# A change to a kernel

A Trainium2 kernel in raw Bass for eight cores. Each change is traced through the code before it is run; then its result is given, and at the end why.

## The inputs

From the reference program:

~~~python
D_MODEL = 1024
BATCH = 8
SEQ = 2048
DEPTH = 1
DEC_BATCH = 128
DEC_SEQ = 1
PAST_LEN = 16384
PAGE_SIZE = 128
D_CONV = D_MODEL
CONV_WIDTH = 31
D_POOL = D_MODEL
POOL_WINDOWS = (2, 4, 8, 16)
POOL_GROUPS = len(POOL_WINDOWS)
POOL_GW = D_POOL // POOL_GROUPS
POOL_MAX = 16
D_FF = ((8 * D_MODEL // 3 + 127) // 128) * 128
N_MOD = 9
D_IN = 2 * D_CONV + D_POOL + 2 * D_MODEL
DN_ALPHA = (2.0 * DEPTH) ** 0.25
DN_BETA = (8.0 * DEPTH) ** -0.25
FFN_RES = 0.5
LN_EPS = 1e-5
kernel_name = "gated_conv_pool_macaron_decoder_step"
def setup_inputs(seed: int = 0) -> dict:
    key = jax.random.key(seed)
    ks = jax.random.split(key, 32)
    f32 = jnp.float32
    def nrm(k, shape, scale):
        return jax.random.normal(k, shape, f32) * scale
    def gain(k, shape):
        return 1.0 + 0.05 * jax.random.normal(k, shape, f32)
    L = DEPTH
    return {
        "x_prompt": nrm(ks[0], (BATCH, SEQ, D_MODEL), 1.0),
        "x_sample": nrm(ks[1], (DEC_BATCH, DEC_SEQ, D_MODEL), 1.0),
        "state_conv": nrm(ks[2], (L, DEC_BATCH, CONV_WIDTH - 1, D_CONV), 0.5),
        "state_pool": nrm(ks[3], (L, DEC_BATCH, POOL_MAX - 1, D_POOL), 1.0),
        "c_prompt": nrm(ks[4], (BATCH, D_MODEL), 1.0),
        "c_sample": nrm(ks[5], (DEC_BATCH, D_MODEL), 1.0),
        "w_ada": nrm(ks[6], (L, D_MODEL, N_MOD * D_MODEL), 0.5 * D_MODEL ** -0.5),
        "b_ada": nrm(ks[7], (L, N_MOD * D_MODEL), 0.01),
        "ffn1_w_in": nrm(ks[8], (L, D_MODEL, 2 * D_FF), D_MODEL ** -0.5),
        "ffn1_w_out": nrm(ks[9], (L, D_FF, D_MODEL), DN_BETA * D_FF ** -0.5),
        "ln1_g": gain(ks[10], (L, D_MODEL)),
        "ln1_b": nrm(ks[11], (L, D_MODEL), 0.02),
        "w_in": nrm(ks[12], (L, D_MODEL, D_IN), D_MODEL ** -0.5),
        "conv_w": nrm(ks[13], (L, CONV_WIDTH, D_CONV), CONV_WIDTH ** -0.5),
        "conv_b": nrm(ks[14], (L, D_CONV), 0.02),
        "conv_ln_g": gain(ks[15], (L, D_CONV)),
        "conv_ln_b": nrm(ks[16], (L, D_CONV), 0.02),
        "w_conv_out": nrm(ks[17], (L, D_CONV, D_MODEL), D_CONV ** -0.5),
        "pool_w": nrm(ks[18], (L, POOL_GROUPS, POOL_GW, POOL_GW), POOL_GW ** -0.5),
        "pool_scale": 1.0 + 0.1 * jax.random.normal(ks[19], (L, D_POOL), f32),
        "w_pool_out": nrm(ks[20], (L, D_POOL, D_MODEL), D_POOL ** -0.5),
        "w_out": nrm(ks[21], (L, D_MODEL, D_MODEL), DN_BETA * D_MODEL ** -0.5),
        "ln2_g": gain(ks[22], (L, D_MODEL)),
        "ln2_b": nrm(ks[23], (L, D_MODEL), 0.02),
        "ffn2_w_in": nrm(ks[24], (L, D_MODEL, 2 * D_FF), D_MODEL ** -0.5),
        "ffn2_w_out": nrm(ks[25], (L, D_FF, D_MODEL), DN_BETA * D_FF ** -0.5),
        "ln3_g": gain(ks[26], (L, D_MODEL)),
        "ln3_b": nrm(ks[27], (L, D_MODEL), 0.02),
    }
~~~

## The kernel

This version passes the check below. Parts that the changes do not touch are left out, as marked.

~~~python
import numpy as np
from contextlib import ExitStack
import concourse.bass as bass
import concourse.mybir as mybir
from concourse.bass_utils import run_bass_kernel_spmd
F32 = mybir.dt.float32
BF16 = mybir.dt.bfloat16
AF = mybir.ActivationFunctionType
ALU = mybir.AluOpType
AX = mybir.AxisListType
D = 1024
KC = 8
DFF = 2816
FC = 22
NP = 1024
# ... lines 16 to 22 left out
NQ = 4
NM = 256
NG = 32
ND = 9
GHAL = 8
# ... lines 28 to 37 left out
        self.W = w
# ... lines 39 to 42 left out
GA = Grp("a", 1044, 348)
# ... lines 44 to 50 left out
        self.met = {}
    def mark(self, *keys, step=1):
        self.n += step
        for k in keys:
            self.at[k] = self.n
        return self.sem, step
    def wait_ge(self, e, key):
        v = self.known.get(key, 0) if not self.known else self.known[key]
        if self.met.get(id(e), 0) < v:
            self.met[id(e)] = v
            e.wait_ge(self.sem, v)
# ... lines 62 to 64 left out
def emit(tables):
# ... lines 66 to 96 left out
    npp_d = dout("npp", [128, KC * NQ * UH])
    gls_d = dout("gls_o", [128, KC * SW])
    ups_d = dout("ups_o", [128, KC * SW])
    ncs_d = dout("ncs", [SW, 29, D])
    nps_d = dout("nps", [SW, 14, D])
    xr_d = {(n, i): dscr("xr%d%s" % (i, n), [KC, 128, g.W], F32)
            for n, g in (("a", GA), ("b", GB)) for i in (1, 2)}
    wp_dr = dscr("wp_dr", [2, 128, SLOT], BF16)
    tp_dr = dscr("tp_dr", [NG, 128, 36 * 32], BF16)
    es = ExitStack()
    with es:
        def sb(name, shape, dt=F32):
            return es.enter_context(nc.sbuf_tensor(name, list(shape), dt))
        ones_bf = sb("ones_bf", [128, 128], BF16)
        bones = sb("bones_sb", [128, 128], BF16)
        mask = sb("mask_sb", [128, 32, 4], BF16)
        cwv = sb("cwv", [128, NG, 36], BF16)
        cpv = sb("cpv", [128, 3, NG])
        pT = sb("pT", [128, 80])
        baT = sb("baT", [128, 72])
        cws = sb("cws", [128, KC, 31])
        modT = sb("modT", [128, 72, 17])
        cin = sb("cin", [128, KC, 17])
        cT = sb("cT", [128, KC, 17], BF16)
        invc = sb("invc_sb", [128, 4, 4, 4])
        epsT = sb("epsT", [128, 2])
        h_t = {"a": sb("hA", [128, KC, GA.W], BF16), "b": sb("hB", [128, KC, GB.W], BF16)}
        VB = sb("VB", [128, KC * GA.W])
        VS = sb("VS", [128, NG * (GHAL + NM)], BF16)
        ring = sb("ring", [128, NSLOT, SLOT], BF16)
        scr = [sb("scr0", [128, GA.W]), sb("scr1", [128, GA.W])]
        XS = sb("XS", [128, 3, GA.W])
        mean_sb = sb("mean_sb", [128, GA.W])
        rstd_sb = sb("rstd_sb", [128, GA.W])
        R = sb("R", [128, 22976], BF16)
        poolw = sb("poolw", [128, 4, 2, 256], BF16)
        ghalo = sb("ghalo", [128, NG, GHAL], BF16)
        uhalo = sb("uhalo", [128, KC, NQ, UH])
        gls = sb("gls", [128, KC, SW])
        ups = sb("ups", [128, KC, SW])
        ctx = sb("ctx", [128, KC, SW])
        mpv = sb("mpv", [128, KC, SW])
        csb = sb("csb", [128, KC, SW])
        sbf = sb("sbf", [128, KC, 2, SW], BF16)
        ncp_sb = sb("ncp_sb", [128, KC, NQ, 8])
        ts = sb("ts", [128, 6, SW])
        ps = es.enter_context(nc.psum_tensor("ps", [128, 8, 512], F32))
        def hid(g, j):
# ... lines 145 to 151 stand in the diff
        tst = VS[:, 0:7 * 1152].rearrange("p (s n) -> p s n", n=1152)
        conv = VB[:, 0:8192].rearrange("p (g n) -> p g n", n=NM)
        sqc = [scr[i // 2][:, (i % 2) * 512:(i % 2) * 512 + 512] for i in range(4)]
        xs_bf = XS[:, :, :].rearrange("p s n -> p (s n)").bitcast(BF16)
        toep = [xs_bf[:, i * 1152:(i + 1) * 1152] for i in range(5)] + [
            poolw[:, :, :, :].rearrange("p a b n -> p (a b n)")[:, 0:1152], cwv[:, :, :].rearrange("p g n -> p (g n)")]
        XV = VB[:, :].rearrange("p (c n) -> p c n", n=GA.W)
        hpre = R[:, 14616:14616 + 8352].rearrange("p (c n) -> p c n", n=GA.W)
        shb = cin[:, :, :].rearrange("p c t -> p (c t)").bitcast(BF16)[:, 0:KC * 17].rearrange("p (c t) -> p c t", t=17)
        pre = [XS[:, i, :] for i in range(3)] + [mean_sb[:, :], rstd_sb[:, :]] + [
            R[:, 8352 + 2088 * i:8352 + 2088 * i + 2088].bitcast(F32) for i in range(3)]
        s1, s2 = mean_sb[:, 0:512], rstd_sb[:, 0:512]
        cms, crs = mean_sb[:, 512:512 + NM], rstd_sb[:, 512:512 + NM]
        rflat = ring[:, :, :].rearrange("p s n -> p (s n)")
        hflat = h_t["a"][:, :, :].rearrange("p c n -> p (c n)")
        tsqv = VS[:, 2816:2816 + KC * 192].rearrange("p (c n) -> p c n", n=192)
        kn = lambda a, n: a.rearrange("p (k n) -> p k n", n=n)
        mslot = [poolw[:, :, :, :].rearrange("p a b n -> p (a b n)").bitcast(F32), mean_sb[:, 0:NP], rstd_sb[:, 0:NP]]
        def wsums(base):
            return [{i: kn(base[:, (i - 1) * 1024:i * 1024], 256) for i in (1, 2, 3, 4)},
                    {1: kn(base[:, 4176:5200], 256), 4: kn(base[:, 5200:6224], 256),
                     2: kn(VS[:, 6264:7288], 256), 3: kn(VS[:, 7288:8312], 256)}]
        wsum = {"f1b": wsums(VS), "f2a": wsums(VS), "f2b": wsums(xs_bf)}
        snap = {"s16": [scr[0][:, 0:522], scr[0][:, 522:1044]], "s167": [scr[1][:, 0:522], scr[1][:, 522:1044]],
                "s1": [poolw[:, :, :, :].rearrange("p a b n -> p (a b n)").bitcast(F32)[:, 0:522],
                         cwv[:, :, :].rearrange("p g n -> p (g n)").bitcast(F32)[:, 0:522]]}
        xsl = XS[:, :, :].rearrange("p s n -> p (s n)")
        class Quad:
            def __init__(self, g, hh, tbufs, other, xb, yb, cb):
                self.H = (NP + SW if g.s else NP) // 2
                self.nh = len(yb)
                self.w = self.H // self.nh
                self.hh, self.xb, self.yb, self.cb = hh, xb, yb, cb
                H, W = self.H, 2 * self.H
                self.W = W
                self.b11, self.b12 = hh[:, 0:4, 0:H], hh[:, 0:4, H:W]
                self.b21, self.b22 = hh[:, 4:8, 0:H], hh[:, 4:8, H:W]
                self.t1, self.t2, self.t4 = [kn(a[:, 0:4 * H], H) for a in tbufs]
                self.t3 = self.b12
                self.first = other[:, 6:8, :].rearrange("p c n -> p (c n)").bitcast(F32)
            def bank(self, banks):
                return ps[:, banks[0]:banks[0] + self.nh, 0:self.w]
            def snap(self, name, u):
                return (self.first if name == "s16" and u == 0 else snap[name][u % 2])[:, 0:self.H]
            def split(self, a):
                return a.rearrange("p (t n) -> p t n", n=self.w)
        thirds = lambda base: [base[:, i * 2088:(i + 1) * 2088] for i in range(3)]
        Q1 = Quad(GB, h_t["b"], [xs_bf[:, 4176:6224], xs_bf[:, 0:2048], xs_bf[:, 2048:4096]], h_t["a"], ([0], [1]), [2], [3])
        QA = Quad(GA, h_t["a"], thirds(xs_bf), h_t["b"], ([0, 1], [2, 3]), [6, 7], [4, 5])
        QB = Quad(GB, h_t["b"], thirds(VS), h_t["a"], ([0], [1]), [2], [3])
        def wblock(v):
            return v[:, 0:4, 0:256], v[:, 4:8, 0:256], v[:, 0:4, 256:512], v[:, 4:8, 256:512]
        def chunk(base, g, c):
            return base[:, c * g.W:(c + 1) * g.W]
        def hp(c):
            return hpre[:, c, :]
        def pb(b, g):
            return ps[:, 3 * b:3 * b + g.nt, 0:g.NB]
        def pbs(b):
            return ps[:, 3 * b + 2, 328:344]
        def P3(ap, g):
            return ap.rearrange("p (t n) -> p t n", n=g.NB)
        def bank(b, g):
            return [(ps[:, 3 * b + i, 0:n], c0, n) for i, (c0, n) in enumerate(g.tiles)]
        def modp(m, c):
            return modT[:, m * 8 + c, 0:1]
        def mods(m, c):
            return modT[:, m * 8 + c, 1:17]
        def pv(name, c):
            i = PV[name] * 8 + c
            return pT[:, i:i + 1]
        def pooled(g, c):
            return pool3[:, c * g.W:(c + 1) * g.W]
# ... lines 225 to 230 stand in the diff
            out = []
            while c0 < c1:
                t, o = divmod(c0, g.NB)
                n = min(c1 - c0, g.NB - o)
                out.append((ps[:, 3 * b + t, o:o + n], c0, n))
                c0 += n
            return out
        def fold_src(half):
            o = FO if half else 0
            return VS[:, o:o + SLOT]
        def fold_dst(n):
            return mean_sb[:, 0:1024].bitcast(BF16)[:, (n % 4) * 512:(n % 4) * 512 + 512]
        sx480 = h_t["b"][:, :, :].rearrange("p c n -> p (c n)")[:, 0:2 * KC * 480].bitcast(F32).rearrange("p (c n) -> p c n", n=480)
        sx240 = VS[:, 0:2 * KC * 240].bitcast(F32).rearrange("p (c n) -> p c n", n=240)
        ADA_AT = {("ma", "b", 2): 11, ("ma", "b", 4): 12, ("ma", "b", 6): 13, ("ma", "a", 0): 14, ("ma", "a", 2): 15,
                  ("mb", "b", 5): 16, ("mb", "a", 1): 17}
        def paced(st, u):
            if u <= DETOUR:
                return 1 if u < (GB if st == "f2a" else GA).nt else 0
            return 2 if u == FC - 1 else 1 - u % 2
        MID_FOLDS = [(), (), (0,), (3,), (6,), (9,), (12,), (15,)]
        FOLDS = [(), (), (1, 2), (4, 5), (7, 8), (10, 11), (13, 14), ()]
        GATE = {2: 0.5 / ALPHA, 5: 0.5 / ALPHA, 8: 0.5 / ALPHA}
        UORD = (6, 0, 4, 2, 7, 1, 5, 3)
        SLAST = {"o1a": "1a", "o1b": "1b", "ma": "2a", "mb": "2b", "o2a": "3a"}
        TPARTS = ((0, 512), (512, 320), (832, 192))
        YSLOTS = [[xsl[:, 0:512], xsl[:, 512:1024]], [xsl[:, 1024:1344], xsl[:, 1344:1664]],
                  [xsl[:, 1664 + 192 * i:1856 + 192 * i] for i in range(7)]]
        signals = {}
        def signal(name):
            if name not in signals:
                signals[name] = Signal(es.enter_context(nc.semaphore(name)), tables.get(name, {}))
            return signals[name]
        P = signal("pe_acc")
        A = signal("act_out")
        V = signal("dve_out")
        def DM(name):
            return signal("d_" + name)
        ring_uses = {}
        ring_known = tables.get("ring_uses", {})
        def rslot(key):
            return ring_known.get(key, 0) % NSLOT
        def wsig(key, h):
            return DM("w%d%d" % (rslot(key), h))
        def wv(key, kn, cw):
            return ring[:, rslot(key), 0:kn * cw].rearrange("p (k n) -> p k n", n=cw)
        def ring_slots(i):
            return [s for s in range(NSLOT) if s * SLOT < (i + 1) * 2816 and i * 2816 < (s + 1) * SLOT]
# ... lines 279 to 302 left out
        def tensor_program(e):
# ... lines 304 to 466 left out
                        p5(u - 1)
                        hook(u - 1)
                        p4(u - 1)
                    if u < FC:
                        p6(u)
                    if u > 0:
                        p3(u - 1)
                    if u < FC:
                        p2(u)
                        p7(u)
            def h_ready(g, ln, k):
                if ln == "0a":
                    (A if k in (1, 4, 6) else V).wait_ge(e, ("h", ln, k))
                else:
                    A.wait_ge(e, ("h", ln, k))
                if g.s:
                    V.wait_ge(e, ("hs", ln, 7 if ln == "0a" else k))
                    V.wait_ge(e, ("hpad", ln))
            def ffn_out(g, st, fin, hook, mid=None):
                for oc in range(KC):
                    key = (st, oc)
                    v = wv(key, FC, 128)
                    take_group(oc % 2, g, V, ("v", st, oc))
                    for k in range(FC):
                        if k % 11 == 0:
                            wsig(key, k // 11).wait_ge(e, key)
                        if oc == 0:
                            V.wait_ge(e, ("hid", fin, k))
                        if mid is not None and k == FC // 2:
                            mid(oc)
                        ins = mmk(bank(oc % 2, g), v[:, k, :], hid(g, k), k, FC)
                        if k == 10:
                            ins.then_inc(*P.mark(("lo", key)))
                    ins.then_inc(*P.mark(("o", st, oc), ("hi", key)))
                    hook(oc)
            def fold_step(n):
                half, c = divmod(n, KC)
                gi, ic = divmod(c, 2)
                src = fold_src(half).rearrange("p (k n) -> p k n", n=512)
                V.wait_ge(e, ("poolw", 2 * gi + 1))
                DM("s_wp%d" % half).wait_ge(e, half)
                take([6 + c % 2], A, ("fold", n))
                e.matmul(ps[:, 6 + c % 2, :], poolw[:, gi, 0, ic * 128:(ic + 1) * 128], src[:, 2 * gi, :],
                         start=True, stop=False)
                e.matmul(ps[:, 6 + c % 2, :], poolw[:, gi, 1, ic * 128:(ic + 1) * 128], src[:, 2 * gi + 1, :],
                         start=False, stop=True).then_inc(*P.mark(("fold", n)))
            def conv_unit(st, u):
                take([6 + u % 2], A, ("csq", st, 2 * u + 1))
                for t in range(2):
                    gi = 2 * u + t
                    DM("tl%d" % (gi % NTOEP)).wait_ge(e, (st, gi))
                    DM("gr%d" % (gi // 4 % 2)).wait_ge(e, (st, gi // 4))
                    V.wait_ge(e, ("ghal", st))
                    for d in range(ND):
                        ins = e.matmul(ps[:, 6 + u % 2, t * NM:(t + 1) * NM], toep[gi % NTOEP][:, d * 128:(d + 1) * 128],
                                       GP[:, gi, GHAL - d:GHAL - d + NM], start=(d == 0), stop=(d == ND - 1))
                ins.then_inc(*P.mark(("conv", st, u)))
            def conv_ln(st):
                V.wait_ge(e, ("cacc", st))
                DM("s_v").wait_ge(e, 0)
                take([6], V, ("cvar", st))
                for t in range(2):
                    ins = e.matmul(ps[:, 6, :], bones[:, :], scb[:, t].rearrange("p a n -> p (a n)"),
                                   start=(t == 0), stop=(t == 1))
                ins.then_inc(*P.mark(("cst", st)))
                yield
                for k in range(NG // 2 + 1):
                    yield
            def sample_conv():
                yield
                V.wait_ge(e, "sbf")
                take([7], V, "sst")
                for c in range(KC):
                    ins = e.matmul(ps[:, 7, 0:32], ones_bf[:, :], sbf[:, c].rearrange("p a n -> p (a n)"),
                                   start=(c == 0), stop=(c == KC - 1))
                ins.then_inc(*P.mark("sst"))
                yield
                yield
            def proj(key, b, g, cc, rhs, before=None, order=None, done=(), free=False):
                v = wv(key, KC, 512)
                order = list(range(KC)) if order is None else list(order)
                for n, k in enumerate(order):
                    wsig(key, k // 4).wait_ge(e, key)
                    if before is not None:
                        before(k)
                    ins = mmk(bank(b, g), v[:, k, cc * 128:(cc + 1) * 128], rhs(k), n, KC)
                    if free and k == 3 and n < KC - 1:
                        ins.then_inc(*P.mark(("lo", key)))
                ins.then_inc(*P.mark(*done, *([("hi", key)] if free else []), *([("lo", key)] if free and order[-1] == 3 else [])))
            def gated(st, g, w_g0, ykey, name, rhs, before, order):
                hh = h_t[g.name]
                for half in range(2):
                    gk, yk = (st, "g%d" % (w_g0 + half)), (st, ykey, half)
                    for cc in range(4):
                        oc = half * 4 + cc
                        take_group(0, g, A, ("tanh", st, name, oc))
                        proj(gk, 0, g, cc, lambda k: hh[:, k, :], done=[("ga", st, name, oc)], free=cc == 3)
                        if oc > 0:
                            bg.step(2)
                        take_group(1, g, V, ("gm", st, name, oc))
                        proj(yk, 1, g, cc, rhs, before, order, [("gy", st, name, oc)], cc == 3)
                        if (st, name, oc) in ADA_AT:
                            ada(ADA_AT[st, name, oc], direct=xs_bf[:, 0:SLOT])
                        bg.step(2 if oc else 3)
            def mixer(st, g, ln):
# ... lines 572 to 584 left out
                for i, c in enumerate(UORD):
# ... lines 586 to 603 left out
                gated(st, g, 8, "po", "b", lambda c: pooled(g, c), pooled_ready, UORD)
                bg.drain()
                gated(st, g, 6, "co", "a", lambda c: chunk(VS, g, c), silu_ready, None)
                for oc in range(KC):
                    take_group(oc % 2, g, V, ("v", st, oc))
                    proj((st, "o", oc // 4), oc % 2, g, oc % 4, lambda c: pooled(g, c),
# ... lines 610 to 677 left out
        def scalar_program(e):
# ... lines 679 to 786 left out
            def conv_ln(st, g):
# ... lines 788 to 796 left out
                for k in range(NG // 2 + 1):
                    u = k - 1
                    if u >= 0:
                        c = u // 2
                        for t in range(2):
                            gi = 2 * u + t
                            V.wait_ge(e, ("cn", st, u))
                            if gi == 0:
# ... lines 805 to 807 left out
                            act(slst[:, c % 4, gi % 4, :], conv[:, gi, :], AF.Silu, ("cs", st, gi),
                                bias=cpv[:, 2, gi:gi + 1], scale=cpv[:, 1, gi:gi + 1])
# ... lines 810 to 835 left out
            def mixer(st, g, behind, other):
# ... lines 837 to 847 left out
                def conv_unit(u):
# ... lines 849 to 859 left out
                    for t in range(2):
                        gi = 2 * u + t
                        pc = ps[:, 6 + u % 2, t * NM:(t + 1) * NM]
                        act(conv[:, gi, :], pc, AF.Identity, ("cv", st, gi), bias=cpv[:, 0, gi:gi + 1])
                        act(sq[:, t * NM:(t + 1) * NM], pc, AF.Square, ("csq", st, gi), bias=cpv[:, 0, gi:gi + 1])
                for i, c in enumerate(UORD):
# ... lines 866 to 868 left out
                    if i >= 2:
                        V.wait_ge(e, ("pl", st, UORD[i - 2]))
# ... lines 871 to 875 left out
                    if g.s:
                        for q in range(NQ):
# ... lines 878 to 992 left out
        def vector_program(e):
# ... lines 994 to 1127 left out
            def sums(g, st, name, oc, r0, n):
# ... lines 1129 to 1131 left out
                for i in range(2):
# ... lines 1133 to 1143 left out
                    last = oc == KC - 1
                    tt(hh[:, i, r0:r0 + n] if last else acc, first, a, ALU.add, ("ls" if i else "la", st, oc),
                       *([("sum", name)] if i and last else []))
# ... lines 1147 to 1194 left out
            def build_toep(gi):
                o = tst[:, gi % 7, :]
                DM("s_w").wait_ge(e, 1)
                if gi >= 7:
                    DM("tw%d" % (gi % 7)).wait_ge(e, gi - 7)
                tt(o.rearrange("p (d c q) -> p d c q", d=ND, q=4), mask[:, :, :].unsqueeze(1).to_broadcast([128, ND, 32, 4]),
                   cwv[:, gi, :].rearrange("p (d q) -> p d q", q=4).unsqueeze(2).to_broadcast([128, ND, 32, 4]),
                   ALU.mult, ("toep", gi))
# ... lines 1203 to 1229 left out
                yield
                b2 = lambda a: a.unsqueeze(1).to_broadcast([128, 2, NM])
                for k in range(NG // 2 + 1):
                    if k < NG // 2:
                        cu = conv[:, 2 * k:2 * k + 2, :]
                        tt(cu, cu, b2(cms), ALU.subtract, ("cc", st, k))
                        A.wait_ge(e, ("crstd", st))
                        V.wait_ge(e, ("cc", st, k))
                        tt(cu, cu, b2(crs), ALU.mult, ("cn", st, k))
                    yield
            def sample_conv():
                stt(csb[:, :, :], gls[:, :, :], 1.0, cws[:, :, 30:31].to_broadcast([128, KC, SW]), ALU.mult, ALU.mult, "sc0")
                V.wait_ge(e, "sc0")
                tt(csb[:, :, :], csb[:, :, :], ctx[:, :, :], ALU.add, "sc1")
                V.wait_ge(e, "sc1")
                cpy(sbf[:, :, 0, :], csb[:, :, :], "sc2")
                tt(sbf[:, :, 1, :], csb[:, :, :], csb[:, :, :], ALU.mult, "sbf")
                yield
                t0, t1 = ts[:, 0, :], ts[:, 1, :]
                so = ps[:, 7, 0:32]
                P.wait_ge(e, "sst")
                cpy(t0, so[:, 0:16], "st0")
                V.wait_ge(e, "st0")
                tt(t1, t0, t0, ALU.mult, "st1")
                V.wait_ge(e, "st1")
                tt(t1, so[:, 16:32], t1, ALU.subtract, "svar", ("sst"))
                yield
                b3 = lambda t: t.unsqueeze(1).to_broadcast([128, KC, SW])
                p3 = lambda nm: pT[:, PV[nm] * 8:PV[nm] * 8 + 8].unsqueeze(2).to_broadcast([128, KC, SW])
                cs = csb[:, :, :]
                V.wait_ge(e, "sbf")
                tt(cs, cs, b3(t0), ALU.subtract, "sc3")
                A.wait_ge(e, "srstd")
                V.wait_ge(e, "sc3")
                tt(cs, cs, b3(t1), ALU.mult, "sc4")
                V.wait_ge(e, "sc4")
                tt(cs, cs, p3("cln_g"), ALU.mult, "sc5")
                V.wait_ge(e, "sc5")
                tt(cs, cs, p3("cln_b"), ALU.add, "scn")
                yield
            def conv_sums(st, u):
                if u == 0:
                    return
                cu = lambda w: conv[:, 2 * w:2 * w + 2, :].rearrange("p t n -> p (t n)")
                l2 = lambda a: a.rearrange("p (t n) -> p t n", t=2)
                last = u == NG // 2 - 1
                A.wait_ge(e, ("csq", st, 2 * u + 1))
                for i, (acc, cur, z0) in enumerate(((s1, cu(u), cu(0)), (s2, sqc[u % 4], sqc[0]))):
                    if u > 1:
                        V.wait_ge(e, ("ca", st, u - 1, i))
                    if last:
                        DM("gr0").wait_ge(e, (st, 6))
                        DM("gr1").wait_ge(e, (st, 7))
                    tt(scb[:, :, i, :] if last else l2(acc), l2(z0 if u == 1 else acc), l2(cur), ALU.add,
                       ("ca", st, u, i), *([("cacc", st)] if last and i else []))
            def pool_sums(st, g, i, c):
                gi = c // 2
                w = POOL_W[gi]
                b = i % 2
                first = st == "ma"
                U, Pp, Q = UPQ[:, 3 * b], UPQ[:, 3 * b + 1], UPQ[:, 3 * b + 2]
# ... lines 1291 to 1296 stand in the diff
                    V.wait_ge(e, "uh0")
                if w == 2:
                    tt(pl4[:, 1:4], U[:, 0:3, UH:UR], U[:, 1:4, UH:UR], ALU.subtract, ("pl0", st, c))
                    tt(pl4[:, 0], U[:, 3, UH - 1:UR - 1], U[:, 0, UH:UR], ALU.subtract, ("pl1", st, c), ("pl", st, c))
                    if first:
                        V.wait_ge(e, ("pl1", st, c))
                        mset(pl4[:, 0, 0:1], 0.0, ("pl", st, c))
                    if g.s:
                        V.wait_ge(e, ("sps", c))
                        tt(pl[:, NP:NP + SW], mpv[:, c, :], ups[:, c, :], ALU.subtract, ("pl", st, c))
                    return
                tt(Pp[:, 1:4, 2:UR], U[:, 1:4, 2:UR], U[:, 0:3, 2:UR], ALU.add, ("p2a", st, c))
                tt(Pp[:, 0, 2:UR], U[:, 0, 2:UR], U[:, 3, 1:UR - 1], ALU.add, ("p2", st, c))
                V.wait_ge(e, ("p2", st, c))
                tt(Q[:, 2:4, 3:UR], Pp[:, 2:4, 3:UR], Pp[:, 0:2, 3:UR], ALU.add, ("p4a", st, c))
                tt(Q[:, 0:2, 3:UR], Pp[:, 0:2, 3:UR], Pp[:, 2:4, 2:UR - 1], ALU.add, ("p4", st, c))
                V.wait_ge(e, ("p4", st, c))
                Sb = Q
                if w >= 8:
                    tt(Pp[:, :, 4:UR], Q[:, :, 4:UR], Q[:, :, 3:UR - 1], ALU.add, ("p8", st, c))
                    V.wait_ge(e, ("p8", st, c))
                    Sb = Pp
                if w >= 16:
                    tt(Q[:, :, UH:UR], Pp[:, :, UH:UR], Pp[:, :, UH - 2:UR - 2], ALU.add, ("p16", st, c))
                    V.wait_ge(e, ("p16", st, c))
                    Sb = Q
                stt(pl4, Sb[:, :, UH:UR], 1.0 / w, U[:, :, UH:UR], ALU.mult, ALU.subtract, ("pl2", st, c), ("pl", st, c))
                if first:
                    t16 = ts[:, 2, :].rearrange("p (q m) -> p q m", q=4)
                    DM("s_k").wait_ge(e, 2)
                    if i > 0:
                        V.wait_ge(e, ("pl", st, UORD[i - 1]))
                    tt(t16, Sb[:, :, UH:UH + 4], invc[:, gi], ALU.mult, ("t16", c))
                    V.wait_ge(e, ("t16", c))
                    V.wait_ge(e, ("pl2", st, c))
                    tt(pl4[:, :, 0:4], t16, U[:, :, UH:UH + 4], ALU.subtract, ("pl", st, c))
                if g.s:
                    V.wait_ge(e, ("sps", c))
                    stt(pl[:, NP:NP + SW], ups[:, c, :], 1.0 / w - 1.0, mpv[:, c, :], ALU.mult, ALU.add, ("pl", st, c))
            def gated(st, g, name):
                for oc in range(KC):
                    if oc > 0:
                        bg.step(2)
                    z = scr[oc % 2][:, 0:g.W]
                    m1 = m1_of(g, oc)
                    A.wait_ge(e, ("tanh", st, name, oc))
                    P.wait_ge(e, ("gy", st, name, oc))
                    if name == "b":
                        if oc >= 5:
                            A.wait_ge(e, ("cs", st, min(NG - 1, (oc + 1) * g.W // NM)))
                        V.wait_ge(e, ("pl", st, UORD[7]))
                        stt(P3(m1, g), P3(z, g), 1.0, pb(1, g), ALU.add, ALU.mult, ("gm", st, name, oc), ("gz", st, name, oc))
                    else:
                        stt(P3(z, g), P3(z, g), 1.0, pb(1, g), ALU.add, ALU.mult, ("gm", st, name, oc))
                        V.wait_ge(e, ("gm", st, name, oc))
                        V.wait_ge(e, ("gm", st, "b", oc))
                        tt(pooled(g, oc), z, m1, ALU.add, ("mg", st, oc), ("gz", st, name, oc))
                        if st == "mb" and 3 <= oc <= 6:
                            if oc == 3:
                                P.wait_ge(e, ("ada", 17))
                                for c in range(KC):
                                    A.wait_ge(e, ("h", "2a", c))
                                    V.wait_ge(e, ("hs", "2a", c))
                                V.wait_ge(e, ("hpad", "2a"))
                            token_sum(QA, "f2a", oc - 2)
                    if (st, name, oc) in ADA_AT:
                        ada(ADA_AT[st, name, oc])
                    bg.step(2 if oc else 3)
            def mixer(st, g, name, xsig):
                if st == "ma":
                    P.wait_ge(e, ("fold", 15))
                    mset(GP[:, :, 0:GHAL], 0.0, ("ghal", st))
                else:
                    P.wait_ge(e, ("gy", "ma", "a", 7))
                    cpy(GP[:, :, 0:GHAL], ghalo[:, :, :], ("ghal", st))
                for c in range(KC):
# ... lines 1373 to 1383 stand in the diff
                           z[:, 0:n1].rearrange("p (t n) -> p t n", n=g.NB), ALU.mult, ("glu0", st, c))
                        tt(s_[:, n1:NP], ps[:, 5, 0:NP - n1], z[:, n1:NP], ALU.mult, ("glus", st, c))
                        tt(gls[:, c, :], pbs(1), z[:, NP:NP + SW], ALU.mult, ("glu", st, c))
                    else:
                        tt(P3(s_, g), pb(1, g), P3(z, g), ALU.mult, ("glus", st, c))
                        tt(ncp_sb[:, c, :, :], pb(1, g).rearrange("p t (q n) -> p (t q) n", n=NM)[:, :, NM - 8:NM],
                           z.rearrange("p (q n) -> p q n", n=NM)[:, :, NM - 8:NM], ALU.mult, ("glu", st, c))
                    bg.step(1)
                bg.drain()
                if st == "ma":
                    for b in range(2):
                        mset(UPQ[:, 3 * b, :, 0:UH], 0.0, "uh0")
                for i, c in enumerate(UORD):
                    pool_sums(st, g, i, c)
                    if i > 0:
                        conv_sums(st, 2 * i - 2)
                        conv_sums(st, 2 * i - 1)
                conv_sums(st, NG // 2 - 2)
                conv_sums(st, NG // 2 - 1)
                if st == "ma":
                    for c in range(KC):
                        DM("gr%d" % (c % 2)).wait_ge(e, (st, c))
                    cpy(ghalo[:, :, :], GP[:, :, NM:NM + GHAL], "ghalo")
                bg.add(conv_ln(st))
                if g.s:
                    bg.add(sample_conv())
                gated(st, g, "b")
                bg.drain()
                gated(st, g, "a")
                for oc in range(KC):
                    DM("xi%d" % (oc % 3)).wait_ge(e, (st, oc))
                    if oc == 0:
                        A.wait_ge(e, ("cs", st, NG - 1))
                        V.wait_ge(e, ("mg", st, 7))
                    resid(g, st, name, oc, 5, XS[:, oc % 3, 0:g.W] if g.s else mslot[oc % 3], False)
                    if st == "mb" and oc == 4:
                        P.wait_ge(e, ("gy", "mb", "a", 7))
                        weight_sum("f2a", 0, 3, 2, 1, 4)
            mset(ones_bf[:, :], 1.0 / D, "ones")
            mset(epsT[:, 0:1], EPS, "eps")
            mset(epsT[:, 1:2], EPS_DN, "eps")
            mset(h_t["a"][:, :, NP + SW:GA.W], 0.0, ("hpad", "0a"))
            DM("s_p").wait_ge(e, 1)
            for m, f in GATE.items():
                tmul(baT[:, m * 8:(m + 1) * 8], baT[:, m * 8:(m + 1) * 8], f, ("ba", m))
            mset(hpre[:, :, NP + SW:GA.W], 0.0, "hprepad")
            ada(2)
            scaled(0, 4)
            ada(3)
            scaled(4, 8)
            keep(0)
            keep(1)
            keep(2)
            ada(0)
            ada(1)
            mod_wait(e, (0, 0), (0, 4))
            A.wait_ge(e, "cT")
            cpy(shb, modT[:, 0:8, :], "shb")
            for c in (0, 2, 3, 5, 7):
                mod_wait(e, (0, c), (1, c))
                DM("s_x%d" % c).wait_ge(e, 0)
                tsc(h_t["a"][:, c, 0:NP], chunk(VB, GA, c)[:, 0:NP], modp(1, c), modp(0, c), ALU.mult, ALU.add, ("h", "0a", c))
            tt(ctx[:, :, :], XV[:, :, NP:NP + SW], modT[:, 8:16, 1:17], ALU.mult, ("hst", "0a"))
            V.wait_ge(e, ("hst", "0a"))
            tt(h_t["a"][:, :, NP:NP + SW], ctx[:, :, :], modT[:, 0:8, 1:17], ALU.add, ("hs", "0a", 7))
            P.wait_ge(e, ("shift", 1))
            p6 = ps[:, 6, 0:136].rearrange("p (i t) -> p i t", t=17)
            cpy(csb[:, :, :], p6[:, :, 1:17], "shift0")
            cpy(mpv[:, :, 0:1], p6[:, :, 0:1], "shift1")
            keep(3)
            def hook_f1a(j):
                if j < 8:
                    finish_early(j - 4)
# ... lines 1457 to 1506 left out
            mset(R[:, 0:FC * GA.W].rearrange("p (j n) -> p j n", n=GA.W)[:, :, NP + SW:GA.W], 0.0, "hidpad")
# ... lines 1508 to 1680 left out
        def sync_program(e):
            bg = Steps()
            def ln(g, name, mod, dst, tiles):
                r0, rn = tiles[0][0], sum(n for _, n in tiles)
                for i in range(len(tiles)):
                    yield
                for k in range(KC + 2):
                    c = k - 1
                    if 0 <= c < KC:
                        v = chunk(VB, g, c)[:, r0:r0 + rn]
                        A.wait_ge(e, ("lnb", name, c))
                        if mod is None:
                            nn = min(rn, (NP + SW if g.s else NP) - r0)
                            e.dma_start(out=dst[c][:, r0:r0 + nn], in_=v[:, 0:nn]).then_inc(*DM("yo%d" % c).mark((name, c), step=16))
                        else:
                            if g.s:
                                pass
                            e.dma_start(out=dst[c], in_=v).then_inc(*DM("xo%d" % c).mark((name, c), step=16))
                    yield
            def feed(st, src, name, n, c):
                if c >= KC:
                    return
                if c >= 3:
                    V.wait_ge(e, ("v", st, c - 3))
                elif st == "o2a":
                    P.wait_ge(e, ("p", "f2a", FC - 1, 3))
                elif st == "ma":
                    P.wait_ge(e, ("ada", 15))
                elif st == "mb":
                    if c == 0:
                        P.wait_ge(e, ("conv", "mb", NG // 2 - 1))
                    else:
                        V.wait_ge(e, ("cn", "mb", NG // 2 - 1))
                if name is not None:
                    DM("xo%d" % c).wait_ge(e, (name, c))
                e.dma_start(out=mslot[c % 3] if st == "mb" else XS[:, c % 3, 0:n], in_=src[c]).then_inc(*DM("xi%d" % (c % 3)).mark((st, c), step=16))
            def tload(st, gi):
                if gi >= NG:
                    return
                if gi >= NTOEP:
                    P.wait_ge(e, ("conv", st, (gi - NTOEP) // 2))
                DM("tw%d" % (gi % 7)).wait_ge(e, gi)
                e.dma_start(out=toep[gi % NTOEP], in_=tp_dr[gi]).then_inc(*DM("tl%d" % (gi % NTOEP)).mark((st, gi), step=16))
            def mixer(st, g, prev, x1):
                P.wait_ge(e, ("fold", 15))
                V.wait_ge(e, ("toep", NG - 1))
                V.wait_ge(e, ("v", prev, 7))
                for c in range(KC):
                    if c > 0:
                        bg.step(1)
                    V.wait_ge(e, ("glus", st, c))
# ... lines 1732 to 1738 stand in the diff
                    bg.step(1)
                bg.drain()
                for u in range(NG // 2):
                    tload(st, 2 * u + NTOEP)
                    tload(st, 2 * u + NTOEP + 1)
                def siluln(c):
                    d_ = chunk(VS, g, c)[:, 0:NP]
                    A.wait_ge(e, ("cs", st, 4 * c + 3))
                    P.wait_ge(e, ("conv", st, NG // 2 - 1))
                    if st == "ma":
                        V.wait_ge(e, "ghalo")
                    for i in range(4):
                        e.dma_start(out=d_[32 * i:32 * i + 32, :].rearrange("c (q m) -> c q m", q=NQ),
                                    in_=slst[:, c % 4, i, :]).then_inc(*DM("sw%d" % (c % 4)).mark((st, c), step=16))
                for c in range(KC):
                    siluln(c)
                for c in range(3):
                    feed(st, x1, prev_ln(st), g.W, c)
                for c in range(3, KC):
                    feed(st, x1, prev_ln(st), g.W, c)
            def prev_ln(st):
                return {"ma": "1a", "mb": "1b"}[st]
            e.dma_start(out=cin[:, :, :], in_=c_all.rearrange("p (c t) -> p c t", t=17)).then_inc(*DM("s_c").mark(0, step=16))
            e.dma_start(out=baT[:, :], in_=ba_d[:, :]).then_inc(*DM("s_p").mark(0, step=16))
            e.dma_start(out=pT[:, :], in_=pv_d[:, :]).then_inc(*DM("s_p").mark(1, step=16))
            for i in range(0, KC, 2):
                e.dma_start(out=chunk(VB, GA, i), in_=x_d["a"][i]).then_inc(*DM("s_x%d" % i).mark(0, step=16))
            e.dma_start(out=cws[:, :, :], in_=cws_d.rearrange("p (c k) -> p c k", k=31)).then_inc(*DM("s_k").mark(0, step=16))
            e.dma_start(out=cpv[:, :, :], in_=cpv_d.rearrange("p (r g) -> p r g", g=NG)).then_inc(*DM("s_k").mark(1, step=16))
            e.dma_start(out=invc[:, :, :, :], in_=invc_d.rearrange("p (g q m) -> p g q m", g=4, q=4)).then_inc(*DM("s_k").mark(2, step=16))
            for gi in range(NG):
                V.wait_ge(e, ("toep", gi))
                if gi == 1:
                    e.dma_start(out=sx480, in_=sconvT.rearrange("c p n -> p c n")).then_inc(*DM("sx480").mark(0, step=16))
                e.dma_start(out=tp_dr[gi], in_=tst[:, gi % 7, :]).then_inc(*DM("tw%d" % (gi % 7)).mark(gi, step=16))
            for c in range(KC):
                if c < 2:
                    V.wait_ge(e, ("fe", 2))
                    A.wait_ge(e, ("fez", 2))
                else:
                    A.wait_ge(e, ("h", "0b", c - 2))
                e.dma_start(out=XS[:, c % 2, 0:GB.W], in_=x_d["b"][c]).then_inc(*DM("xi%d" % (c % 2)).mark(("0b", c), step=16))
                if c == 1:
                    for gi in range(NG - 7, NG):
                        DM("tw%d" % (gi % 7)).wait_ge(e, gi)
                    e.dma_start(out=sx240, in_=spoolT.rearrange("c p n -> p c n")).then_inc(*DM("sx240").mark(0, step=16))
            bg.add(ln(GA, "1a", 3, xr_d["a", 1], GA.tiles))
            for j in range(FC):
                bg.step(1)
# ... lines 1788 to 1886 left out
def make_in_maps(x_prompt, x_sample, state_conv, state_pool, c_prompt, c_sample,
# ... lines 1888 to 1922 left out
    for i in range(8):
        m = dict(shared)
        xg = xp[i].reshape(2, NM, NQ, KC, 128).transpose(0, 3, 4, 2, 1).reshape(2, KC, 128, NP)
# ... lines 1926 to 1939 left out
def kernel(**inputs):
# ... lines 1941 to 1945 left out
    R = res.results
    yp, ys, ncp, npp, ncs, nps = [], [], [], [], [], []
    for i in range(8):
        r = R[i]
        ya, yb = r["y_a"], r["y_b"]
        yg = np.stack([ya[:, :, 0:NP], yb], axis=0).reshape(2, KC, 128, NQ, NM)
        yp.append(yg.transpose(0, 4, 3, 1, 2).reshape(2 * NP, D))
        ys.append(ya[:, :, NP:NP + SW].reshape(D, SW).T[:, None, :])
        t = r["ncp"].reshape(128, KC, NQ, 8).transpose(3, 2, 1, 0).reshape(32, D)
        ncp.append(t[2:])
        t = r["npp"].reshape(128, KC, NQ, UH).transpose(3, 2, 1, 0).reshape(4 * UH, D)
# ... lines 1957 to 1964 left out
~~~

## The check

Each version is built for the chip and then run in the instruction-level simulator with its race detector on. The run must end, and the outputs must be finite and agree with the reference within bounds. A version can fail by a data race, a semaphore race, a deadlock, NaN or inf, wrong values, a read of memory that it has not written, or a refusal by the build. The simulator fills memory that was never written with NaN and refuses most reads of bytes that still belong to an earlier tile.

## Change 1, to the kernel above

~~~diff
--- before.py
+++ after.py
@@ -145,7 +145,6 @@
             return R[:, j * g.W:(j + 1) * g.W]
         pool3 = R[:, 0:8352]
         UPQ = R[:, 8352:8352 + 12576].bitcast(F32).rearrange("p (b q n) -> p b q n", b=6, q=NQ)
-        glst = R[:, 20928:22976].rearrange("p (s n) -> p s n", s=2)
         scb = R[:, 20928:21952].rearrange("p (t a n) -> p t a n", t=2, a=2)
         slst = R[:, 18848:22944].rearrange("p (s g n) -> p s g n", s=4, g=4)
         GP = VS[:, :].rearrange("p (g n) -> p g n", n=GHAL + NM)
@@ -225,6 +224,8 @@
         def lnsum(g, i, r0, n):
             hh = h_t[g.name]
             return hh[:, 2 + 2 * i:4 + 2 * i, :].rearrange("p c n -> p (c n)").bitcast(F32)[:, r0:r0 + n]
+        def staged(c):
+            return R[:, UORD[c] * GA.W:UORD[c] * GA.W + NP]
         def m1_of(g, oc):
             return R[:, 8352 + oc * 2088:8352 + oc * 2088 + 2 * g.W].bitcast(F32) if oc < 5 else chunk(VB, g, oc)
         def pieces(b, g, c0, c1):
@@ -1291,6 +1292,9 @@
                 pl = pooled(g, c)
                 pl4 = pl[:, 0:NP].rearrange("p (q n) -> p q n", n=NM)
                 A.wait_ge(e, ("U", st, i))
+                for n in range(KC):
+                    if UORD[n] in (c, c - 1, c + 1):
+                        DM("gr%d" % (n % 2)).wait_ge(e, (st, n))
                 if i >= 2:
                     V.wait_ge(e, ("pl", st, UORD[i - 2]))
                 if first:
@@ -1373,11 +1377,9 @@
                     if c > 0:
                         bg.step(1)
                     z = scr[c % 2][:, 0:g.W]
-                    s_ = glst[:, c % 2, :]
+                    s_ = staged(c)
                     P.wait_ge(e, ("gl", st, c))
                     A.wait_ge(e, ("z", st, c))
-                    if c >= 2:
-                        DM("gr%d" % (c % 2)).wait_ge(e, (st, c - 2))
                     if g.s:
                         n1 = 2 * g.NB
                         tt(s_[:, 0:n1].rearrange("p (t n) -> p t n", n=g.NB), ps[:, 3:5, 0:g.NB],
@@ -1732,7 +1734,7 @@
                     if c == 0 and st == "mb":
                         P.wait_ge(e, ("gy", "ma", "a", 7))
                     for i in range(4):
-                        e.dma_start(out=GP[:, 4 * c + i, GHAL:], in_=glst[32 * i:32 * i + 32, c % 2, :].rearrange(
+                        e.dma_start(out=GP[:, 4 * c + i, GHAL:], in_=staged(c)[32 * i:32 * i + 32, :].rearrange(
                             "c (q m) -> c q m", q=NQ)).then_inc(*DM("gr%d" % (c % 2)).mark((st, c), step=16))
                     if c < NTOEP:
                         tload(st, c)
~~~

### Trace

**1. Hunks in order.**
- `glst` (two 1024-element slots at `R[:, 20928:22976]`) is deleted.
- `staged(c)` is added: `R[:, UORD[c]*1044 : +1024]`, eight slots inside `R[:, 0:8352]`, the bytes of `pool3`.
- `pool_sums` gains waits on `gr0`/`gr1` for staged slots at indices c-1, c and c+1.
- The GLU loop writes `staged(c)` and loses its wait on `gr(c%2)` for `(st, c - 2)`.
- The sync program's four DMAs per c read `staged(c)` and still mark `gr(c%2)` with step 16.

**2. Slot bytes.** With `UORD = (6,0,4,2,7,1,5,3)`, `staged(0)` starts at 6264, `staged(1)` at 0, `staged(4)` at 7308 (ending at 8332) and `staged(7)` at 3132. The order is a permutation, so the eight slots are disjoint and lie below 8352. `UPQ` starts at 8352, so the U planes are clear of them. BF16 starts are element-aligned, and VectorE writes SBUF as before. Bounds and operand legality hold.

**3. Do the new slots hit live data?** In "ma" they cover old `hid` rows; in "mb" they cover the merged `pooled` chunks of "ma". Those are read by the output projections whose `("v", st, oc)` results VectorE handles. The calls that place the mixers among the stages are left out, so that placement cannot be settled here. Nothing printed shows a conflict.

**4. Does pooling overwrite a slot before its DMA has read it?** `pooled(g, c)` is at stride `g.W`. At stride 1044 it meets only slot index c. At a stride of 1024, c=7 covers 7168..8192 and meets slot 6 (ending at 7288) and slot 7. A slot at c-2 ends near 1044c-1064, below 1024c for these c. The test `UORD[n] in (c, c - 1, c + 1)` therefore names every overlapping slot. The set is right; whether each wait proves its DMA finished depends on the counts.

**5. Counts on `gr`.** Each c issues four DMAs of 16, so 64 per c. In "ma", gr0 reaches 64, 128, 192, 256 for c = 0, 2, 4, 6; gr1 reaches the same values for c = 1, 3, 5, 7. `mark` records the value after the last of the four.

**6. What orders c before c+2 on one semaphore?** Before the change, the removed line `DM("gr%d" % (c % 2)).wait_ge(e, (st, c - 2))` stood ahead of VectorE's `glus` write. The sync engine issues DMA c only after `V.wait_ge(e, ("glus", st, c))`. DMA 2 thus could not start before gr0 had reached 64 from DMA 0 alone. That chain is now gone.

Candidates for a replacement in the sync loop: the `glus` wait, `bg.step`, the "mb" wait on `gy`, and `tload`, which for gi < 7 waits only on `tw`. None waits on `gr`. In the GLU loop, P `gl` and A `z` remain; they concern PSUM and scr, and their printed parts never involve `gr`. The printed lines leave DMAs 0, 2, 4 and 6 free to be in flight on gr0 together.

**7. Run the waits.** VectorE at i=0, c=6 takes n = 0, 4, 6: gr0 ≥ 64, ≥ 192, ≥ 256. The last is the full "ma" total and is sound. The first two can be met by mixtures, such as three DMAs of c=0 plus one of c=2. At i=1, c=0, n = 1 and 5: gr1 ≥ 64 and ≥ 192, while c=7 may be in flight.

TensorE's `DM("gr%d" % (gi // 4 % 2)).wait_ge(e, (st, gi // 4))` for gi = 0 also asks gr0 ≥ 64, after its wait on `tl0`.

**8. Does issue order on the sync queue save it?** The Trainium skill's DMA page says that completion is not FIFO per issuing engine, that each DMA's up to 16 engines finish independently, and that a threshold on a semaphore shared by DMAs in flight can pass on a later DMA's early increments. So the queue does not close the gap.

**9. Remaining places.** `conv_sums` at the last unit waits `gr0` for 6 and `gr1` for 7, both totals, so writing `scb` is safe. The `ghalo` copy waits for every c before reading GP, ending on totals. "mb" values continue from 256 with the same flaw. The new waits name DMAs issued from earlier `glus` writes, so no cycle appears.

**10. Weighing.** Space and slot overlap close. Intermediate thresholds on gr0 can be met by different increments, because the only wait that serialized same-parity DMAs was removed. The structure is present on every schedule. The forecast is a semaphore race, met at the first partial `gr` wait in "ma".

Verdict before the run: it fails with a semaphore race (chance of passing: 7 in 100).

### Result

The version failed with a semaphore race.

~~~text
SemaphoreRace: DVE (I-13180) waits for semaphore $116 d_gr0 >= 64, which can be met by SP (I-15688) (incremented it to 16), SP (I-15689) (incremented it to 32), SP (I-15690) (incremented it to 48), SP (I-15691) (incremented it to 64) and also by SP (I-15740) (incremented it to 208), SP (I-15741) (incremented it to 224), SP (I-15742) (incremented it to 240), SP (I-15743) (incremented it to 256): on hardware the wait may pass after either.
~~~

## Trying a fix

Steps 6 and 7 found it: DVE's wait for d_gr0 >= 64 is the n = 0 wait of `pool_sums`; I-15688 to I-15691 are c = 0's four DMAs, I-15740 to I-15743 c = 6's. SP must complete c - 2 before issuing c; waiting there covers every reader and keeps eight slots.

~~~diff
--- before.py
+++ after.py
@@ -1734,4 +1734,6 @@
                     if c == 0 and st == "mb":
                         P.wait_ge(e, ("gy", "ma", "a", 7))
+                    if c >= 2:
+                        DM("gr%d" % (c % 2)).wait_ge(e, (st, c - 2))
                     for i in range(4):
                         e.dma_start(out=GP[:, 4 * c + i, GHAL:], in_=staged(c)[32 * i:32 * i + 32, :].rearrange(
~~~

Each group of four DMAs now starts after the previous group on its semaphore has reached its full count, so waits at 64, 128 and 192 on VectorE and TensorE have one set of increments. The "mb" groups follow VectorE's `ghalo` waits. SP waits only for DMAs already issued, so no cycle or extra semaphore arises. The remaining risk is a data race on R[:, 0:8352] with left-out code, hidden so far. Chance of passing: 87 in 100.

The patched version passed the check.

The run confirms that the wait on SP closes the reported race, and the check found no other fault; the patched version was not run on a chip. It is a cure. Same-parity loads of `GP` no longer overlap, and each wait holds SP's later work, such as `tload`. "SP must complete c - 2 before issuing c" is too strong: a semaphore per c would also make the thresholds unambiguous.

## Why change 1 failed

The deciding rule comes from the Trainium skill's DMA page: a wait on a semaphore shared by DMAs in flight can pass on a later DMA's increments. Before the change, VectorE's wait ahead of `glus` kept same-parity loads apart.

The trace in hindsight. The forecast was right. Steps 6 and 7 decided it. Step 9 gives a wrong reason for `scb`: with `glst` gone, the DMAs that load `GP` no longer read those bytes, so the waits on the totals protect nothing there. Step 3 rested on left-out stage placement and said so; step 6 covers only printed lines. The message settles that the increments of c=6 are ordered neither after DVE's first wait nor after the increments of c=0 that it counts; the patch supplies the second order. It does not show the TensorE or gr1 waits of step 7; in the patched version the wait on SP orders those increments too.

To carry over. When a change removes a buffer-reuse wait, check whether that wait also kept DMAs sharing one semaphore from being in flight together; if so, and nothing else orders them, waits below the final total can become ambiguous.
